# A change to a kernel

A Trainium2 kernel in Tile. Each change is traced through the code before it is run; then its result is given, and at the end why.

## The inputs

From the reference program:

~~~python
D_MODEL = 1024
BATCH = 1
SEQ = 1024
DEPTH = 1
D_CONV = D_MODEL
CONV_A_WIDTH = 3
EXPAND = 2
D_INNER = EXPAND * D_MODEL
HEAD_DIM = 64
N_HEADS = D_INNER // HEAD_DIM
N_GROUPS = 4
D_STATE = 128
SSD_CONV_WIDTH = 4
CHUNK = 128
D_XBC = D_INNER + 2 * N_GROUPS * D_STATE
D_FF = 2816
FFN_CONV_WIDTH = 3
N_IN = 2 * D_MODEL + 3 * D_CONV + D_INNER + D_XBC + N_HEADS
EPS = 1e-5
DT_MIN = 1e-3
DT_MAX = 1e-1
kernel_name = "hybrid_shortconv_ssd_gated_merge_convffn"
_drawn_inputs = setup_inputs
def setup_inputs(seed: int = 0) -> dict:
    key = jax.random.key(seed)
    ks = jax.random.split(key, 24)
    f32 = jnp.float32
    def nrm(k, shape, scale):
        return jax.random.normal(k, shape, f32) * scale
    dt0 = jnp.exp(jax.random.uniform(ks[9], (DEPTH, N_HEADS), f32)
                  * (np.log(DT_MAX) - np.log(DT_MIN)) + np.log(DT_MIN))
    dt_bias = dt0 + jnp.log(-jnp.expm1(-dt0))
    return {
        "x": nrm(ks[0], (BATCH, SEQ, D_MODEL), 1.0),
        "norm_mix_w": 1.0 + nrm(ks[1], (DEPTH, D_MODEL), 0.02),
        "w_in": nrm(ks[2], (DEPTH, D_MODEL, N_IN), D_MODEL ** -0.5),
        "conv_a_w": nrm(ks[3], (DEPTH, CONV_A_WIDTH, D_CONV), CONV_A_WIDTH ** -0.5),
        "w_a_out": nrm(ks[4], (DEPTH, D_CONV, D_MODEL), D_CONV ** -0.5),
        "ssd_conv_w": nrm(ks[5], (DEPTH, SSD_CONV_WIDTH, D_XBC), SSD_CONV_WIDTH ** -0.5),
        "ssd_conv_b": nrm(ks[6], (DEPTH, D_XBC), 0.02),
        "dt_bias": dt_bias,
        "a_log": jnp.log(jax.random.uniform(ks[7], (DEPTH, N_HEADS), f32, 1.0, 16.0)),
        "d_skip": 1.0 + nrm(ks[8], (DEPTH, N_HEADS), 0.02),
        "ssd_norm_w": 1.0 + nrm(ks[10], (DEPTH, D_INNER), 0.02),
        "w_s_out": nrm(ks[11], (DEPTH, D_INNER, D_MODEL), D_INNER ** -0.5),
        "w_o": nrm(ks[12], (DEPTH, D_MODEL, D_MODEL), D_MODEL ** -0.5),
        "norm_ffn_w": 1.0 + nrm(ks[13], (DEPTH, D_MODEL), 0.02),
        "w_up": nrm(ks[14], (DEPTH, D_MODEL, 2 * D_FF), D_MODEL ** -0.5),
        "ffn_conv_w": nrm(ks[15], (DEPTH, FFN_CONV_WIDTH, D_FF), FFN_CONV_WIDTH ** -0.5),
        "ffn_conv_b": nrm(ks[16], (DEPTH, D_FF), 0.02),
        "w_down": nrm(ks[17], (DEPTH, D_FF, D_MODEL), D_FF ** -0.5),
        "final_norm_w": 1.0 + nrm(ks[18], (D_MODEL,), 0.02),
    }
def setup_inputs(seed=0):
    import zlib
    import numpy as np
    out = dict(_drawn_inputs(seed))
    spreads = {}
    factors = {'ssd_conv_b': 4.161,
     'd_skip': 8.0,
     'ssd_norm_w': 5.981,
     'norm_ffn_w': 4.302,
     'ffn_conv_b': 6.617,
     'final_norm_w': 2.902}
    for name, (base, spread) in spreads.items():
        noise = np.random.default_rng([zlib.crc32(name.encode()), seed]).standard_normal(out[name].shape)
        drawn = base * np.exp(spread * noise) if base else spread * noise
        out[name] = __import__('jax').numpy.asarray(drawn.astype(out[name].dtype))
    for name, factor in factors.items():
        out[name] = (out[name] * factor).astype(out[name].dtype)
    return out
~~~

## The kernel

This version passes the check below. Parts that the changes do not touch are left out, as marked.

~~~python
from contextlib import ExitStack
import concourse.bass as bass
import concourse.tile as tile
from concourse import mybir
from concourse._compat import with_exitstack
from concourse.masks import make_identity
F32 = mybir.dt.float32
F32R = mybir.dt.float32r
AF = mybir.ActivationFunctionType
ALU = mybir.AluOpType
PSUM = bass.MemoryType.PSUM
DRAM = bass.MemoryType.DRAM
P = 128
SEQ = 1024
DM = 1024
HALF = 512
NK = DM // P
NG = 4
NH = 32
HG = NH // NG
HD = 64
DFF = 2816
NFF = DFF // P
KF = NFF // 2
NCH = SEQ // P
EPS = 1e-5
GA, GS, BA, CA, VA, ZZ, XB, BB, CB = 0, 8, 16, 24, 32, 40, 56, 72, 76
NIN = 80 * P
NRAW, NW, NWX, NBIG, NB4, NC2, NT2, NROW = 3, 11, 4, 14, 3, 6, 3, 6
LO_DVE = ("t1", "b22")
NWAT = 1
BEFORE = (
    ("xb", 16), ("z", 0), ("xb", 18), ("z", 2), ("xb", 20), ("xb", 22), ("xb", 0), ("xb", 2),
)
BESIDE = (
    ("xb", 4), ("z", 4), ("xb", 6), ("z", 6), ("ca", 0), ("ca", 1), ("ba", 0),
    ("xb", 8), ("z", 8), ("xb", 10), ("z", 10), ("ca", 2), ("ca", 3), ("ba", 2),
    ("xb", 12), ("z", 12), ("xb", 14), ("z", 14), ("ca", 4), ("ca", 5), ("ba", 4),
    ("ca", 6), ("ca", 7), ("ba", 6), ("gs", 0), ("gs", 2), ("gs", 4), ("gs", 6), ("ga", 6),
)
D0, DSTEP = 11, 6
STAGES = LOAD_M, LOAD_IN, DECAY, TRANS, LOAD_Z, DIAG, SQUARES, NORM = -9, -8, -6, -4, -3, 0, 3, 6
AHEAD = 300
LATE, LATE4, FIN4 = 2, 4, 2
def f32(ap):
    return ap.bitcast(F32)
@with_exitstack
def tile_block(
    ctx: ExitStack,
    tc: tile.TileContext,
    x: bass.AP,
# ... lines 52 to 71 left out
):
    nc = tc.nc
    pe, dve, act, pool, sp = nc.tensor, nc.vector, nc.scalar, nc.gpsimd, nc.sync
    def mkpool(name, bufs, **kw):
        return ctx.enter_context(tc.tile_pool(name=name, bufs=bufs, **kw))
    cst = mkpool("cst", 1)
    wp = mkpool("wp", 1)
    big = mkpool("big", 1)
    scr = mkpool("scr", 1)
# ... lines 81 to 83 left out
    scm = mixer.enter_context(tc.tile_pool(name="scm", bufs=1))
    cur = {"b4": scm, "n": NB4}
    def big_tile(name, dt=F32, shape=(P, 4, HALF)):
        return big.tile(list(shape), dt, tag="big", name=name, bufs=NBIG)
    def s4(name):
        return scr.tile([P, SEQ + 4], F32, tag="s4", name=name, bufs=3)
    def b4(name, shape=(P, SEQ)):
        return cur["b4"].tile(list(shape), F32, tag="b4", name=name, bufs=cur["n"])
    def extra_tile(name, dt=F32, shape=(P, 4, HALF)):
        return cur["x"].tile(list(shape), dt, tag="x", name=name, bufs=4)
    def c2(name, dt=F32):
        return scr.tile([P, HALF], dt, tag="c2", name=name, bufs=NC2)
    def t2(name):
        return scr.tile([P, HALF], F32, tag="t2", name=name, bufs=NT2)
    def w2(name, tag="w", dt=F32R):
        return wp.tile([P, HALF], dt, tag=tag, name=name, bufs=NW if tag == "w" else NWX)
    def row(name, w=2 * P):
        return cur["row"].tile([P, w], F32, tag="row", name=name, bufs=NROW)
    def tiny(name, w=1):
        return scr.tile([P, w], F32, tag="tiny", name=name, bufs=12)
    def mm_tile(name):
        return psm.tile([P, HALF], F32, tag="mm", name=name)
    def sd_tile(name):
        return psm.tile([P, HALF], F32, tag="sd", name=name)
    def const(shape, name, src=None):
        t = cst.tile(shape, F32, name=name)
        if src is not None:
            sp.dma_start(t, src)
        return t
    def split(v, hi, lo, eng=None):
        act.copy(hi, v)
        (eng or pool).tensor_tensor(lo, v, f32(hi), op=ALU.subtract)
    def wsplit(v, name, eng=None, tag="w"):
        hi, lo = w2(f"h_{name}", tag), w2(f"l_{name}", tag)
        split(v, hi, lo, eng)
        return hi, lo
    def load(src, name, pool=None):
        raw = (pool or wp).tile([P, 1024], F32, tag="raw", name=f"raw_{name}", bufs=2 if pool else NRAW)
        sp.dma_start(raw, src)
        return raw
    ident = const([P, P], "ident")
    make_identity(nc, ident)
    nhalf = const([P, 1], "nhalf")
    dve.memset(nhalf, -0.5)
    epsc = const([P, 1], "epsc")
    dve.memset(epsc, EPS)
    pows = []
    def rms_rows(src, wb, name, dst, junk=None):
        ss = tiny(f"ss_{name}")
        act.activation(dst if junk is None else junk, src, AF.Square, accum_out=ss)
        rs = tiny(f"rs_{name}")
        dve.tensor_scalar(rs, ss, 1.0 / DM, EPS, op0=ALU.mult, op1=ALU.add)
        r = tiny(f"r_{name}")
        pows.append(pool.tensor_tensor(r, rs, nhalf, op=ALU.pow))
        dve.scalar_tensor_tensor(dst, src, r, wb, op0=ALU.mult, op1=ALU.mult)
    def transposed(v, name, f=sd_tile):
        pts = []
        for q in range(2):
            pt = (sd_tile, f)[q](f"pt{q}_{name}")
            for k in range(4):
                kk = 4 * q + k
                pe.transpose(pt[:, k * P : (k + 1) * P], v[:, kk * P : (kk + 1) * P], ident)
            pts.append(pt.rearrange("p (k t) -> p k t", k=4))
        return pts
    COMBOS = ("a11", "a12", "a22", "s1", "s2", "s3", "s4")
    def operand(name, first=True):
        names = COMBOS[:2] if first else COMBOS[2:]
        return {
            c: (big_tile(f"{name}{c}h", F32R), big_tile(f"{name}{c}l", F32R)) for c in names
        }
    def fill_first(A, v, t, name):
        ts = slice(t * P, (t + 1) * P)
        for pt, c in zip(transposed(v, name), ("a11", "a12")):
            split(pt, A[c][0][:, :, ts], A[c][1][:, :, ts], dve)
    def fill_second(A, vts, name):
        pts, sls, sm = [], [], []
        for v, t in vts:
            pts.append(transposed(v, f"{name}{t}", mm_tile))
            sls.append(slice(t * P, (t + 1) * P))
        def piece(nm, i, f):
            return f(f"{nm}_{name}{vts[i][1]}").rearrange("p (k t) -> p k t", k=4)
        def wx(nm):
            return w2(nm, "wx", F32)
        def put(c, i, val, eng=dve):
            split(val, A[c][0][:, :, sls[i]], A[c][1][:, :, sls[i]], eng)
        def whole(c, i, f):
            o = piece(c, i, f)
            hi, lo = (f32(t[:, :, sls[i]]) for t in A[c])
            pool.tensor_tensor(o, hi, lo, op=ALU.add)
            return o
        both = range(len(vts))
        a11 = [whole("a11", i, c2) for i in both]
        s1 = [piece("s1", i, c2) for i in both]
        for i in both:
            act.copy(s1[i], pts[i][1])
            dve.tensor_tensor(s1[i], s1[i], pts[i][0], op=ALU.add)
            put("s1", i, s1[i])
        s3 = [piece("s3", i, wx) for i in both]
        for i in both:
            dve.tensor_tensor(s1[i], s1[i], a11[i], op=ALU.subtract)
            put("s2", i, s1[i])
            dve.tensor_tensor(s3[i], a11[i], pts[i][0], op=ALU.subtract)
        a12 = [whole("a12", i, wx) for i in both]
        for i in both:
            put("s3", i, s3[i], pool)
            put("a22", i, pts[i][1])
        for i in both:
            dve.tensor_tensor(a12[i], a12[i], s1[i], op=ALU.subtract)
            put("s4", i, a12[i])
    def product(ps, c, w, start=True, stop=True):
        hi, lo = (t.rearrange("p (k c) -> p k c", k=4) for t in w)
        n = 0
        for wt, ct in ((hi, c[0]), (hi, c[1]), (lo, c[0])):
            for k in range(4):
                pe.matmul(
                    ps, wt[:, k, :], ct[:, k, :],
                    start=(start and n == 0), stop=(stop and n == 11),
                )
                n += 1
    class Pair:
        def __init__(self, A, src1, src2, name, pool=None):
            self.A, self.src2, self.name = A, src2, name
            self.r1 = load(src1, f"1{name}", pool)
        def prod(self, c, v, nm, f=mm_tile):
            name = self.name
            ps = f(f"p{nm}{name}")
            eng = dve if nm in LO_DVE else pool
            tag = "wx" if nm in ("t4", "b22") else "w"
            product(ps, self.A[c], wsplit(v, f"{nm}{name}", eng, tag))
            tick()
            return ps
        def first(self, d1, late=False):
            self.d1 = d1
            p = self.prod("a11", self.r1[:, :HALF], "b11")
            self.m1 = c2(f"m1{self.name}")
            act.copy(self.m1, p)
            p = self.prod("a12", self.r1[:, HALF:], "b21")
            dve.tensor_tensor(d1[:, :HALF], self.m1, p, op=ALU.add)
            if not late:
                self.operands()
        def operands(self):
            name, b11 = self.name, self.r1[:, :HALF]
            self.r2 = load(self.src2, f"2{name}")
            self.t1, self.t2 = t2(f"t1{name}"), t2(f"t2{name}")
            pool.tensor_tensor(self.t1, self.r2[:, :HALF], b11, op=ALU.subtract)
            pool.tensor_tensor(self.t2, self.r2[:, HALF:], self.t1, op=ALU.subtract)
        def second(self, d2):
            name, m1, d1 = self.name, self.m1, self.d1
            b21, t1, tb = self.r1[:, HALF:], self.t1, self.t2
            b12, b22 = self.r2[:, :HALF], self.r2[:, HALF:]
            p5 = self.prod("s1", t1, "t1", sd_tile)
            p = self.prod("s2", tb, "t2")
            u2 = c2(f"u2{name}")
            dve.tensor_tensor(u2, m1, p, op=ALU.add)
            t3 = t2(f"t3{name}")
            pool.tensor_tensor(t3, b22, b12, op=ALU.subtract)
            p = self.prod("s3", t3, "t3")
            u3 = c2(f"u3{name}")
            dve.tensor_tensor(u3, u2, p, op=ALU.add)
            dve.tensor_tensor(u2, u2, p5, op=ALU.add)
            dve.tensor_tensor(d2[:, HALF:], u3, p5, op=ALU.add)
            pool.tensor_tensor(tb, tb, b21, op=ALU.subtract)
            p = self.prod("a22", tb, "t4", sd_tile)
            dve.tensor_tensor(d1[:, HALF:], u3, p, op=ALU.subtract)
            p = self.prod("s4", b22, "b22", sd_tile)
            dve.tensor_tensor(d2[:, :HALF], u2, p, op=ALU.add)
    def pair(A, src1, src2, name, d1, d2):
        p = Pair(A, src1, src2, name)
        p.first(d1)
        p.second(d2)
    slots, clock = {}, [None]
    def tick():
        if clock[0] is not None:
            clock[0] += 1
            for f in slots.pop(clock[0], ()):
                f()
    xd_ = [dram.tile([P, 10, SEQ], F32, name=f"ssd_in{g}") for g in range(NG)]
    tad = dram.tile([P, NK, SEQ], F32, name="tad")
    gad = dram.tile([P, NK, SEQ], F32, name="gad")
    gsd = dram.tile([P, NK, SEQ], F32, name="gsd")
    mad = dram.tile([P, NK, SEQ], F32, name="mad")
    acd = dram.tile([2, P, P], F32, name="acd")
    yd, rd = {}, {}
    for g in range(NG):
        for hf in range(2):
            yd[g, hf] = dram.tile([P, 4, HALF], F32, name=f"yd{g}{hf}")
            rd[g, hf] = dram.tile([HALF], F32, name=f"rd{g}{hf}")
    ead = dram.tile([2, P, P], F32, name="ead")
    ced = dram.tile([P, 2], F32, name="ced")
    hd = dram.tile([NCH, P, DM], F32, name="hd")
    gd = dram.tile([NFF, P, SEQ], F32, name="gd")
    s3d = dram.tile([KF, P, HALF], F32, name="s3d")
    s21d = dram.tile([KF, P, SEQ], F32, name="s21d")
    s4d = dram.tile([KF, P, HALF], F32, name="s4d")
    td = dram.tile([KF, 4, P, HALF], F32, name="td")
    halves = [slice(0, HALF), slice(HALF, SEQ)]
    QT = 2 * P
    zeros = const([P, 4], "zeros")
    dve.memset(zeros, 0.0)
    nw = s4("nw_mix")[:, :DM]
    xs = []
    for t in range(0, NCH, 2):
        xt = big_tile(f"x{t}", shape=(P, 2, DM))
        for i in range(2):
            sp.dma_start(xt[:, i, :], x[(t + i) * P : (t + i + 1) * P, :])
            xs.append(xt[:, i, :])
            if t + i == NWAT:
                sp.dma_start(nw, norm_mix_w.unsqueeze(0).to_broadcast([P, DM]))
    U = operand("u")
    def u_norm(t):
        rms_rows(xs[t], nw, f"x{t}", xs[t], s4(f"sq{t}")[:, :DM])
    for t in range(4):
        u_norm(t)
        fill_first(U, xs[t], t, f"u{t}")
    rows_ = ExitStack()
    tk = scm.tile([P, 3, 2, 4, NH], F32, name="tk")
    cdb = scm.tile([P, 4, NH, 2], F32, name="cdb")
    tri = scm.tile([P, P], F32, name="tri")
# ... lines 302 to 306 left out
    cur["row"] = rows_.enter_context(tc.tile_pool(name="rowp", bufs=1))
    dt_ps = sd_tile("ps_dt")[:, :QT]
    dt_n = 0
    def dt_weights(v, nm):
        res = []
        for k in range(0, 4, 2):
            hi, lo = (
                w2(f"wdt{nm}{k}{s}")[:, : 2 * 224].rearrange("p (k c) -> p k c", k=2)
                for s in "hl"
            )
            for t in (hi, lo):
                dve.tensor_copy(
                    t, zeros[:, :2].unsqueeze(2).to_broadcast([P, 2, 224])
                )
            split(v[:, k : k + 2, :], hi[:, :, 96:128], lo[:, :, 96:128], dve)
            res.append((hi, lo))
        return res
    def dt_add(w, c, qs):
        nonlocal dt_n
        for q in qs:
            ts = slice((q % 2) * QT, (q % 2 + 1) * QT)
            for wi, ci in ((0, 0), (0, 1), (1, 0)):
                for k in range(4):
                    pe.matmul(
                        dt_ps, w[k // 2][wi][:, k % 2, 96 - 32 * q : 224 - 32 * q],
                        U[c][ci][:, k, ts], start=(dt_n == 0), stop=(dt_n == 95),
                    )
                    dt_n += 1
    wdt = row("wdt").rearrange("p (k c) -> p k c", k=NK)
    sp.dma_start(wdt, w_dt)
    dt1 = dt_weights(wdt[:, :4, :], "1")
    dt_add(dt1, "a11", (0, 1))
    dt2 = dt_weights(wdt[:, 4:, :], "2")
    dt_add(dt2, "a12", (0, 1))
    wdf = row("wdf").rearrange("p (k c) -> p k c", k=NK)[:, :4, :]
    pool.tensor_tensor(wdf, wdt[:, 4:, :], wdt[:, :4, :], op=ALU.subtract)
    head = []
    U.update(operand("u", False))
    for j in range(0, 4, 2):
        for t in (4 + j, 5 + j):
            u_norm(t)
        fill_second(U, [(xs[t], t - 4) for t in (4 + j, 5 + j)], "u")
        p = Pair(U, w_in[GA + j], w_in[GA + j + 1], f"g{GA + j}", cur["row"])
        p.first(b4(f"gt{j}"), True)
        head.append(p)
    p = Pair(U, w_in[GA + 4], w_in[GA + 5], f"g{GA + 4}")
    p.first(s4("gt4")[:, :SEQ], True)
    head.append(p)
    head[0].operands()
    dt_add(dt1, "s1", (2, 3))
    dt3 = dt_weights(wdf, "3")
# ... lines 358 to 362 left out
    act.activation(nega, nega, AF.Exp)
    dve.tensor_scalar(nega, nega, -1.0, None, op0=ALU.mult)
    caw = const([P, NK, 3], "caw", conv_a_w)
    fcw = const([P, NFF, 3], "fcw", ffn_conv_w)
# ... lines 367 to 370 left out
    dve.memset(ones, 1.0)
    def decays(ps):
        zt = row("zt")
        dve.tensor_scalar(zt, ps, dtb, None, op0=ALU.add)
        ee = row("ee")
        act.activation(ee, zt, AF.Abs)
        act.activation(ee, ee, AF.Exp, scale=-1.0)
        s1 = row("s1")
        dve.tensor_scalar(s1, ee, 2.0, None, op0=ALU.add)
        dve.reciprocal(s1, s1)
        dve.tensor_tensor(s1, ee, s1, op=ALU.mult)
        s2 = ee
        dve.tensor_tensor(s2, s1, s1, op=ALU.mult)
        pp = row("pp")
        dve.tensor_scalar(pp, s2, 1.0 / 15, None, op0=ALU.mult)
        for k in (13, 11, 9, 7, 5, 3):
            dve.scalar_tensor_tensor(pp, pp, 1.0 / k, s2, op0=ALU.add, op1=ALU.mult)
        dve.scalar_tensor_tensor(pp, pp, 1.0, s1, op0=ALU.add, op1=ALU.mult)
        dve.tensor_scalar(zt, zt, 0.0, None, op0=ALU.max)
        dtv = s1
        dve.scalar_tensor_tensor(dtv, pp, 2.0, zt, op0=ALU.mult, op1=ALU.add)
        la = zt
        dve.tensor_scalar(la, dtv, nega, None, op0=ALU.mult)
        ac = s2
        for c in range(2):
            cs = slice(c * P, (c + 1) * P)
            dve.tensor_tensor_scan(
                ac[:, cs], ones, la[:, cs], 0.0, op0=ALU.mult, op1=ALU.add
            )
        na = pp
        dve.tensor_scalar(na, ac, -1.0, None, op0=ALU.mult)
        for c in range(2):
            sp.dma_start(acd[c], na[:, c * P : (c + 1) * P])
        ac3 = ac.rearrange("h (c l) -> h c l", c=2)
        ea = row("ea")
        act.activation(ea, ac, AF.Exp)
        for c in range(2):
            sp.dma_start(ead[c], ea[:, c * P : (c + 1) * P])
        dd = la
        dve.tensor_tensor(
            dd.rearrange("h (c l) -> h c l", c=2),
            ac3[:, :, P - 1 : P].to_broadcast([P, 2, P]), ac3, op=ALU.subtract,
        )
        act.activation(dd, dd, AF.Exp)
# ... lines 415 to 418 left out
        sp.dma_start(
            cdb.rearrange("p q h c -> p (q h c)"),
            ced.rearrange("q c -> (q c)").unsqueeze(0).to_broadcast([P, 2 * P]),
        )
        tkf = tk.rearrange("p a c q h -> p (a c q h)")
        for b, arrs in enumerate(((ac, dtv), (dd,))):
            w = len(arrs) * QT
            pt = sd_tile(f"tkp{b}")[:, :w]
            for a, arr in enumerate(arrs):
                for c in range(2):
# ... lines 429 to 431 left out
    def ssd_slot(t):
        return (t // 4, t % 4) if t < 16 else ((t - 16) % 4, 4 + (t - 16) // 4)
    def taps(cv, ci, w, b):
        n = w.shape[1]
        act.activation(
            cv, ci[:, n - 1 : n - 1 + SEQ], AF.Identity, scale=w[:, n - 1 : n], bias=b
        )
        for j in range(n - 1):
            dve.scalar_tensor_tensor(
                cv, ci[:, j : j + SEQ], w[:, j : j + 1], cv, op0=ALU.mult, op1=ALU.add
            )
    def conv4(ci, t):
        cv = b4(f"cv{t}")
        taps(cv, ci, scw[:, t, :], scb[:, t : t + 1])
        act.activation(cv, cv, AF.Silu)
        g, slot = ssd_slot(t)
        act.dma_start(xd_[g][:, slot, :], cv)
    def xbc_pair(t):
        cis = [s4(f"xbc{t + i}") for i in range(2)]
        for ci in cis:
            pool.memset(ci[:, 0:3], 0.0)
        d = [ci[:, 3 : 3 + SEQ] for ci in cis]
        pair(U, w_in[XB + t], w_in[XB + t + 1], f"xb{t}", *d)
        for i in range(2):
            conv4(cis[i], t + i)
    def z_pair(t):
        zs = [b4(f"z{t + i}") for i in range(2)]
        pair(U, w_in[ZZ + t], w_in[ZZ + t + 1], f"z{t}", *zs)
        for i, z in enumerate(zs):
            act.activation(z, z, AF.Silu)
            act.dma_start(xd_[(t + i) // 4][:, 6 + (t + i) % 4, :], z)
    taken = {}
    def ca_pair(i):
        cc = b4(f"cc{i}")
        pr = s4(f"pr{i}")
        pool.memset(pr[:, 0:2], 0.0)
        pv = pr[:, 2 : 2 + SEQ]
        pair(U, w_in[CA + i], w_in[VA + i], f"cv{i}", cc, pv)
        dve.tensor_tensor(pv, pv, cc, op=ALU.mult)
        dve.tensor_scalar(cc, pv, caw[:, i, 2:3], None, op0=ALU.mult)
        for j in range(2):
            dve.scalar_tensor_tensor(
                cc, pr[:, j : j + SEQ], caw[:, i, j : j + 1], cc, op0=ALU.mult, op1=ALU.add
            )
        taken[i] = cc
    def ba_pair(i0):
        bs = [s4(f"ba{i0 + i}")[:, :SEQ] for i in range(2)]
        pair(U, w_in[BA + i0], w_in[BA + i0 + 1], f"ba{i0}", *bs)
        for i in range(2):
            cc = taken.pop(i0 + i)
            dve.tensor_tensor(cc, cc, bs[i], op=ALU.mult)
            sp.dma_start(tad[:, i0 + i, :], cc)
    def gate_pair(b, dst, j):
        gt = [b4(f"gt{b + j + i}") for i in range(2)]
        pair(U, w_in[b + j], w_in[b + j + 1], f"g{b + j}", *gt)
        gates_done(gt, dst, j)
    def gates_done(gts, dst, j):
        for i, gt in enumerate(gts):
            act.activation(gt, gt, AF.Tanh, scale=0.5)
            act.dma_start(dst[:, j + i, :], gt)
# ... lines 492 to 495 left out
        p.second(d2)
        gates_done((p.d1, d2), gad, 2 * i)
    decays(dt_ps)
    rows_.close()
    ssp = mixer.enter_context(tc.tile_pool(name="ssp", bufs=1))
    def heads(t):
        return t.rearrange("p (h d) -> p h d", h=HG)
    def tiles(t):
        return t.rearrange("p (j l) -> p j l", j=4)
    states, stats = {}, {}
    def ssd_chunk(s):
        g, c = divmod(s, NCH)
        nm = f"{g}_{c}"
        q, cc = c // 2, c % 2
        hsl = slice(g * HG, (g + 1) * HG)
        ts = slice(c * P, (c + 1) * P)
        hts = slice((c % 4) * P, (c % 4 + 1) * P)
        hq = slice(q * NH + g * HG, q * NH + (g + 1) * HG)
        m = ssp.tile([P, HG, P], F32, tag="m", name=f"m{nm}", bufs=2)
        act.dma_start(m, acd[cc, hq].unsqueeze(0).to_broadcast([P, HG, P]))
        yield
        inp = ssp.tile([P, 6, P], F32, tag="in", name=f"in{nm}", bufs=2)
        sp.dma_start(inp, xd_[g][:, 0:6, ts])
        xt, bt, ct = inp[:, 0:4, :], inp[:, 4, :], inp[:, 5, :]
        yield
        for h in range(HG):
            a = tk[:, 0, cc, q, g * HG + h : g * HG + h + 1]
            act.activation(m[:, h, :], m[:, h, :], AF.Relu, bias=a)
        act.activation(m, m, AF.Exp, scale=-1.0)
        yield
        px = sd_tile(f"px{nm}")
        for j in range(4):
            pe.transpose(px[:, j * P : (j + 1) * P], xt[:, j, :], ident)
        pb = sd_tile(f"pb{nm}")[:, :P]
        pe.transpose(pb, bt, ident)
        pc = sd_tile(f"pc{nm}")[:, :P]
        pe.matmul(pc, bt, ct, start=True, stop=True)
        xd = c2(f"xd{nm}")
        dve.tensor_tensor(
            heads(xd), heads(px),
            tk[:, 1, cc, q, hsl].unsqueeze(2).to_broadcast([P, HG, HD]), op=ALU.mult,
        )
        xe = c2(f"xe{nm}")
        for h in range(HG):
            hc = slice(h * HD, (h + 1) * HD)
            act.activation(
                xe[:, hc], px[:, hc], AF.Copy,
                scale=tk[:, 2, cc, q, g * HG + h : g * HG + h + 1],
            )
        pool.tensor_tensor(
            xt, xt, dsk[:, 4 * g : 4 * g + 4].unsqueeze(2).to_broadcast([P, 4, P]), op=ALU.mult,
        )
        bk = ssp.tile([P, P], F32, tag="bk", name=f"bk{nm}", bufs=1)
        act.copy(bk, pb)
        cb = ssp.tile([P, P], F32, tag="cb", name=f"cb{nm}", bufs=1)
        dve.tensor_tensor(cb, pc, tri, op=ALU.mult)
        dve.tensor_tensor(m, m, cb.unsqueeze(1).to_broadcast([P, HG, P]), op=ALU.mult)
        yield
        eb = c2(f"eb{nm}")
        if c > 0:
            for i in range(2):
                act.dma_start(
                    tiles(eb)[i * HD : (i + 1) * HD],
                    ead[cc, hq.start + i : hq.stop : 2].unsqueeze(0).to_broadcast([HD, 4, P]),
                )
        zt = ssp.tile([P, 4, P], F32, tag="z", name=f"zt{nm}", bufs=1)
        act.dma_start(zt, xd_[g][:, 6:10, ts])
        yield
        st = states.get(g)
        pd = sd_tile(f"pd{nm}")
        for h in range(HG):
            i, j = h % 2, h // 2
            pe.matmul(
                pd[i * HD : (i + 1) * HD, j * P : (j + 1) * P],
                xd[:, h * HD : (h + 1) * HD], m[:, h, :], start=True, stop=True,
            )
        if st is not None:
            po = sd_tile(f"po{nm}")
            for j in range(4):
                pe.matmul(
                    po[:, j * P : (j + 1) * P], st[:, j * P : (j + 1) * P], ct,
                    start=True, stop=True,
                )
        if c < NCH - 1:
            pst = sd_tile(f"pst{nm}")
            pe.matmul(pst, bk, xe, start=True, stop=True)
        if st is not None and c < NCH - 1:
            pool.tensor_tensor(
                heads(st), heads(st),
                cdb[:, q, hsl, cc : cc + 1].to_broadcast([P, HG, HD]), op=ALU.mult,
            )
        dve.tensor_tensor(xt, xt, tiles(pd), op=ALU.add)
        if st is not None:
            dve.tensor_tensor(eb, po, eb, op=ALU.mult)
            pool.tensor_tensor(xt, xt, tiles(eb), op=ALU.add)
        if c < NCH - 1:
            if st is None:
                st = ssp.tile([P, HALF], F32, tag="st", name=f"st{g}", bufs=1)
                act.copy(st, pst)
                states[g] = st
            else:
                dve.tensor_tensor(st, st, pst, op=ALU.add)
        dve.tensor_tensor(xt, xt, zt, op=ALU.mult)
        yield
        sq = eb
        act.activation(sq, xt.rearrange("p j l -> p (j l)"), AF.Square)
        act.dma_start(yd[g, c // 4][:, :, hts], xt)
        dve.tensor_tensor(sq[:, : 2 * P], sq[:, : 2 * P], sq[:, 2 * P :], op=ALU.add)
        sums = ssp.tile([P, P], F32, tag="ss", name=f"ss{nm}", bufs=1)
        dve.tensor_tensor(sums, sq[:, :P], sq[:, P : 2 * P], op=ALU.add)
        yield
        pn = sd_tile(f"pn{nm}")[:, :1]
        pe.matmul(pn, sums, ones[:, :1], start=True, stop=True)
        rs = tiny(f"yss{nm}")
        dve.tensor_scalar(rs, pn, 1.0 / HALF, EPS, op0=ALU.mult, op1=ALU.add)
        if c % 4 == 0:
            stats[g, c // 4] = tiny(f"yr{nm}", 4)
        r = stats[g, c // 4]
        pool.tensor_tensor(r[:, c % 4 : c % 4 + 1], rs, nhalf, op=ALU.pow)
        if c % 4 == 3:
            sp.dma_start(rd[g, c // 4].rearrange("(c p) -> p c", c=4), r)
        yield
    def at(n, f):
        slots.setdefault(n, []).append(f)
    NS = NG * NCH
    for s in range(NS):
        d = D0 + DSTEP * s
        ch = ssd_chunk(s)
        for o in STAGES:
            at(d + o, lambda ch=ch: next(ch))
    def run(kind, i):
        if kind == "xb":
            xbc_pair(i)
        elif kind == "z":
            z_pair(i)
        elif kind == "ca":
            ca_pair(i)
        elif kind == "ba":
            ba_pair(i)
        else:
            gate_pair(*((GA, gad) if kind == "ga" else (GS, gsd)), i)
    for item in BEFORE:
        run(*item)
# ... lines 639 to 641 left out
    while slots:
        tick()
    clock[0] = None
    mixer.close()
    late = ExitStack()
    cur["x"] = late.enter_context(tc.tile_pool(name="scx", bufs=1))
    def sub(o, p, q, eng=dve):
        eng.tensor_tensor(o, p, q, op=ALU.subtract)
    def add(o, p, q, eng=dve):
        eng.tensor_tensor(o, p, q, op=ALU.add)
    def w_sums(k):
        r, r2 = (s4(f"wd{f}{k}")[:, :SEQ] for f in range(2))
        for f, t in enumerate((r, r2)):
            sp.dma_start(t, w_down[f * KF + k])
        b11, b12 = (r[:, h] for h in halves)
        b21, b22 = (r2[:, h] for h in halves)
        sub(b11, b12, b11)
        sub(b12, b22, b12, pool)
        sub(b22, b22, b11)
        sub(b21, b22, b21, pool)
        for i, t in enumerate((b11, b22, b12, b21)):
            sp.dma_start(td[k, i], t)
    def ta_half(hf, res):
        for q in range(2):
            new = extra_tile if hf and q else big_tile
            hi, lo = new(f"tah{hf}{q}", F32R), new(f"tal{hf}{q}", F32R)
            res.append((hi, lo))
            for k in range(0, 4, 2):
                raw = load(
                    tad[:, 4 * q + k : 4 * q + k + 2, hf * HALF : (hf + 1) * HALF],
                    f"ta{hf}{q}{k}",
                ).rearrange("p (k t) -> p k t", k=2)
                split(raw, hi[:, k : k + 2, :], lo[:, k : k + 2, :], dve)
                yield
    def y_a(hf, ta, beside):
        sl = halves[hf]
        for j in range(NK):
            raw = load(w_a_out[j], f"wa{hf}{j}")
            ps = mm_tile(f"ya{hf}{j}")
            for q in range(2):
                w = wsplit(raw[:, halves[q]], f"wa{hf}{j}{q}", pool if q else dve)
                product(ps, ta[q], w, start=q == 0, stop=q == 1)
            gh = t2(f"ga{hf}{j}")
            sp.dma_start(gh, gad[:, j, sl])
            dve.scalar_tensor_tensor(gh, gh, 1.0, ps, op0=ALU.add, op1=ALU.mult)
            sp.dma_start(mad[:, j, sl], gh)
            beside(j)
    def y_half(hf, res):
        for g in range(NG):
            rb = c2(f"rb{hf}{g}")
            sp.dma_start(
                rb,
                rd[g, hf].unsqueeze(0).to_broadcast([P, HALF]),
            )
            hi, lo = big_tile(f"yh{hf}{g}", F32R), big_tile(f"yl{hf}{g}", F32R)
            res.append((hi, lo))
            yt = (extra_tile if hf else big_tile)(f"y{hf}{g}")
            sp.dma_start(yt, yd[g, hf])
            for j in range(0, 4, 2):
                raw = yt[:, j : j + 2, :]
                for i in range(2):
# ... lines 703 to 705 left out
                    )
                split(raw, hi[:, j : j + 2, :], lo[:, j : j + 2, :], dve)
                yield
    def s_out(hf, ys, beside):
        sl = halves[hf]
        mg = []
        for q in range(2):
            new = extra_tile if hf and q else big_tile
            mg.append((new(f"mh{hf}{q}", F32R), new(f"ml{hf}{q}", F32R)))
        for j in range(NK):
            ps = mm_tile(f"so{hf}{j}")
            for kk in range(2):
                raw = load(w_s_out[kk * NK + j], f"ws{hf}{j}{kk}")
                for i in range(2):
                    g = 2 * kk + i
                    w = wsplit(raw[:, halves[i]], f"ws{hf}{j}{g}", pool if i else dve)
                    product(ps, ys[g], w, start=g == 0, stop=g == NG - 1)
            gs, ma = c2(f"gs{hf}{j}"), c2(f"ma{hf}{j}")
            sp.dma_start(gs, gsd[:, j, sl])
            sp.dma_start(ma, mad[:, j, sl])
            dve.scalar_tensor_tensor(gs, gs, 1.0, ps, op0=ALU.add, op1=ALU.mult)
            dve.tensor_tensor(gs, gs, ma, op=ALU.add)
            hi, lo = mg[j // 4]
            split(gs, hi[:, j % 4, :], lo[:, j % 4, :])
            beside(j)
        return mg
    hs = {}
    nwf = s4("nw_ffn")[:, :DM]
    sp.dma_start(nwf, norm_ffn_w.unsqueeze(0).to_broadcast([P, DM]))
    def out_proj(mg, t0, nt, parts=(0, 1)):
        for n in parts:
            ns = slice(n * HALF, (n + 1) * HALF)
            pss = [(sd_tile if n == 1 and nt == 4 else mm_tile)(f"wo{n}{t0 + t}") for t in range(nt)]
            for kp in range(4):
                raw = load(w_o[4 * n + kp], f"wo{n}{t0}{kp}")
                ws = [
                    wsplit(
                        raw[:, i * HALF : (i + 1) * HALF], f"wo{n}{t0}{kp}{i}",
                        dve if i == 1 else pool,
# ... lines 745 to 760 left out
    def load_x(hf):
        for tp in range(2):
            t0 = 4 * hf + 2 * tp
            ht = extra_tile(f"h{t0}", shape=(P, 2, DM))
            sp.dma_start(ht, x[t0 * P : (t0 + 2) * P, :].rearrange("(t p) c -> p t c", t=2))
            hs[t0], hs[t0 + 1] = ht[:, 0, :], ht[:, 1, :]
# ... lines 767 to 779 left out
    def all_sums():
        for k in range(KF):
            w_sums(k)
            yield
    def beside(*gens):
        return lambda j: [next(g, None) for g in gens]
    sums = all_sums()
    ta0, ta1, ys0, ys1 = [], [], [], []
    for _ in ta_half(0, ta0):
# ... lines 789 to 796 left out
    def fill_beside(j):
        if j % 2 == 0:
            fill_first(V, v_norm(j // 2), j // 2, f"v{j // 2}")
    V = operand("v")
# ... lines 801 to 809 left out
    def ffn_first(i, late=False):
        cis[i] = ci = s4(f"fci{i}")
        pool.memset(ci[:, 0:2], 0.0)
        ffn[i] = Pair(V, w_up[i], w_up[NFF + i], f"up{i}")
        ffn[i].first(ci[:, 2 : 2 + SEQ], late)
# ... lines 815 to 822 left out
    cur.update(b4=scf, n=NB4 + 1)
    def side(name, src):
        t = scf.tile([P, SEQ], F32, tag="side", name=name, bufs=2)
        sp.dma_start(t, src)
        return t
# ... lines 828 to 856 left out
    sp.dma_start(nwo, final_norm_w.unsqueeze(0).to_broadcast([P, DM]))
    def mms(ps, t, k, aa, bb):
        ts = slice(t * P, (t + 1) * P)
        pe.matmul(ps, aa[0][:, ts], bb[0], start=k == 0, stop=False)
        pe.matmul(ps, aa[0][:, ts], bb[1], start=False, stop=False)
        pe.matmul(ps, aa[1][:, ts], bb[0], start=False, stop=k == KF - 1)
    def operands(name, srcs):
        n = 2 * len(srcs)
        hi = big_tile(f"{name}h", F32R, (P, n, HALF))
        lo = big_tile(f"{name}l", F32R, (P, n, HALF))
        for j, pr in enumerate(srcs):
            raw = wp.tile([P, 2, HALF], F32, tag="raw", name=f"{name}r{j}", bufs=NRAW)
            for x in range(2):
                sp.dma_start(raw[:, x, :], pr[x])
            js = slice(2 * j, 2 * j + 2)
            act.copy(hi[:, js, :], raw)
            if j == 0:
                sub(lo[:, js, :], raw, f32(hi[:, js, :]))
            else:
                for x, eng in ((0, dve), (1, pool)):
                    sub(lo[:, 2 * j + x, :], raw[:, x, :], f32(hi[:, 2 * j + x, :]), eng)
        return [
            tuple((hi[:, j + x, :], lo[:, j + x, :]) for x in range(2)) for j in range(0, n, 2)
        ]
    def sweep(name, srcs, nprod, late, done, ahead, beside=None):
        banks = [
            [f(f"{name}{i}{t}") for i, f in zip(range(nprod), (mm_tile, sd_tile))]
            for t in range(4)
        ]
        held = []
# ... lines 887 to 902 left out
    def rows_pair(t0):
        rt = big_tile(f"r{t0}", shape=(P, 2, DM))
        sp.dma_start(rt, hd[t0 : t0 + 2].rearrange("t p c -> p t c"))
        return [rt[:, 0, :], rt[:, 1, :]]
    sums = {}
    def norm_part(t, n, o):
        sums[t, n] = ss = tiny(f"os{t}{n}")
        act.activation(o, rows[t][:, halves[n]], AF.Square, accum_out=ss)
    def finish(t, o):
        norm_part(t, 1, o)
        rs = tiny(f"ors{t}")
        add(rs, sums[t, 0], sums[t, 1])
        dve.tensor_scalar(rs, rs, 1.0 / DM, EPS, op0=ALU.mult, op1=ALU.add)
        r = tiny(f"or{t}")
        pool.tensor_tensor(r, rs, nhalf, op=ALU.pow)
        return r
    def wd(f, k, n):
        return w_down[f * KF + k][:, halves[n]]
    def ga(f, k, h):
        return gd[f * KF + k][:, halves[h]]
    rows = []
    def srcs1(k):
        return (ga(0, k, 0), wd(0, k, 0)), (s3d[k], td[k, 2])
    def done1(t, q1, q7):
        if t == 0:
            for t0 in range(0, NCH, 2):
                rows.extend(rows_pair(t0))
        m = c2(f"dm1{t}")
        act.copy(m, q1)
        for cs in halves:
            add(rows[t][:, cs], rows[t][:, cs], q1)
        add(m, m, q7)
        for cs in halves:
            add(rows[4 + t][:, cs], rows[4 + t][:, cs], m, pool)
    sweep("d1", srcs1, 2, LATE, done1, AHEAD)
    def srcs2(k):
        return (s21d[k][:, halves[0]], td[k, 1]), (s21d[k][:, halves[1]], td[k, 0])
    def done2(t, q6, q5):
        m, o = c2(f"dm2{t}"), rows[4 + t]
        act.copy(m, q6)
        add(o[:, :HALF], o[:, :HALF], q6)
        add(m, m, q5)
        for oo in (rows[t][:, HALF:], o[:, HALF:]):
            add(oo, oo, m, pool)
    sweep("d2", srcs2, 2, LATE, done2, AHEAD)
    def srcs3(k):
        return (ga(1, k, 1), td[k, 3]), (ga(1, k, 0), wd(1, k, 0))
    def done3(t, q4, q2):
        o, o1 = rows[4 + t], rows[t][:, :HALF]
        sub(o[:, :HALF], o[:, :HALF], q4)
        add(o1, o1, q2)
        norm_part(t, 0, q2)
        pool.tensor_tensor(o1, o1, nwo[:, :HALF], op=ALU.mult)
    sweep("d3", srcs3, 2, LATE, done3, AHEAD)
    def srcs4(k):
        return ((s4d[k], wd(1, k, 1)),)
    def finish_second(k):
        t = k - FIN4
        if 0 <= t < 4:
            norm_part(4 + t, 0, c2(f"sq0{t}"))
            r, o = finish(4 + t, c2(f"sq1{t}")), rows[4 + t]
            dve.scalar_tensor_tensor(o, o, r, nwo, op0=ALU.mult, op1=ALU.mult)
            sp.dma_start(out[(4 + t) * P : (5 + t) * P, :], o)
    def done4(t, q3):
        o1, o2 = (rows[t][:, cs] for cs in halves)
        add(o2, o2, q3)
        r = finish(t, q3)
        act.activation(o1, o1, AF.Copy, scale=r)
        dve.scalar_tensor_tensor(o2, o2, r, nwo[:, HALF:], op0=ALU.mult, op1=ALU.mult)
        for cs in halves:
            sp.dma_start(out[t * P : (t + 1) * P, cs], rows[t][:, cs])
    sweep("d4", srcs4, 1, LATE4, done4, AHEAD, beside=finish_second)
def layout(inputs):
    import numpy as np
    def cols(w, kk, n):
        k, m = w.shape
        w = w.reshape(k // (P * kk), kk, P, m // n, n)
        return np.ascontiguousarray(w.transpose(0, 3, 2, 1, 4)).reshape(-1, P, kk * n)
    a = {k: np.asarray(v) for k, v in inputs.items()}
    w_in = a["w_in"][0]
    def chan(w):
        return np.ascontiguousarray(w.reshape(w.shape[0], -1, P).transpose(2, 1, 0))
    return {
# ... lines 986 to 993 left out
        "dt_bias": np.tile(a["dt_bias"][0], 4)[:, None],
        "a_log": np.tile(a["a_log"][0], 4)[:, None],
# ... lines 996 to 1006 left out
def kernel(**inputs):
# ... lines 1008 to 1014 left out
    for name, a in layout(inputs).items():
        a = np.ascontiguousarray(a)
        arrays[f"in_{name}"] = a
        args.append(
            nc.dram_tensor(f"in_{name}", a.shape, mybir.dt.from_np(a.dtype), kind="ExternalInput").ap()
        )
    args.append(nc.dram_tensor("out_0", (SEQ, DM), F32, kind="ExternalOutput").ap())
# ... lines 1022 to 1026 left out
~~~

## The check

Each version is built for the chip and then run in the instruction-level simulator with its race detector on. The run must end, and the outputs must be finite and agree with the reference within bounds. A version can fail by a data race, a semaphore race, a deadlock, NaN or inf, wrong values, a read of memory that it has not written, or a refusal by the build. The simulator fills memory that was never written with NaN and refuses most reads of bytes that still belong to an earlier tile. Tile gives a tile its slot at its first write; tiles of one tag take their slots in the order in which the code first writes them, while other ready work may be reordered; a deadlock over slots is found when the kernel is built.

## Change 1, to the kernel above

~~~diff
--- before.py
+++ after.py
@@ -26,7 +26,7 @@
 EPS = 1e-5
 GA, GS, BA, CA, VA, ZZ, XB, BB, CB = 0, 8, 16, 24, 32, 40, 56, 72, 76
 NIN = 80 * P
-NRAW, NW, NWX, NBIG, NB4, NC2, NT2, NROW = 3, 11, 4, 14, 3, 6, 3, 6
+NRAW, NW, NBIG, NB4, NC2, NT2, NROW = 3, 13, 14, 3, 6, 3, 6
 LO_DVE = ("t1", "b22")
 NWAT = 1
 BEFORE = (
@@ -39,7 +39,7 @@
     ("ca", 6), ("ca", 7), ("ba", 6), ("gs", 0), ("gs", 2), ("gs", 4), ("gs", 6), ("ga", 6),
 )
 D0, DSTEP = 11, 6
-STAGES = LOAD_M, LOAD_IN, DECAY, TRANS, LOAD_Z, DIAG, SQUARES, NORM = -9, -8, -6, -4, -3, 0, 3, 6
+STAGES = LOAD_M, LOAD_IN, DECAY, TRANS, LOAD_Z, DIAG, SQUARES, NORM = -9, -9, -6, -4, -3, 0, 3, 6
 AHEAD = 300
 LATE, LATE4, FIN4 = 2, 4, 2
 def f32(ap):
@@ -95,8 +95,8 @@
         return scr.tile([P, HALF], dt, tag="c2", name=name, bufs=NC2)
     def t2(name):
         return scr.tile([P, HALF], F32, tag="t2", name=name, bufs=NT2)
-    def w2(name, tag="w", dt=F32R):
-        return wp.tile([P, HALF], dt, tag=tag, name=name, bufs=NW if tag == "w" else NWX)
+    def w2(name, dt=F32R):
+        return wp.tile([P, HALF], dt, tag="w", name=name, bufs=NW)
     def row(name, w=2 * P):
         return cur["row"].tile([P, w], F32, tag="row", name=name, bufs=NROW)
     def tiny(name, w=1):
@@ -113,14 +113,15 @@
     def split(v, hi, lo, eng=None):
         act.copy(hi, v)
         (eng or pool).tensor_tensor(lo, v, f32(hi), op=ALU.subtract)
-    def wsplit(v, name, eng=None, tag="w"):
-        hi, lo = w2(f"h_{name}", tag), w2(f"l_{name}", tag)
+    def wsplit(v, name, eng=None):
+        hi, lo = w2(f"h_{name}"), w2(f"l_{name}")
         split(v, hi, lo, eng)
         return hi, lo
     def load(src, name, pool=None):
         raw = (pool or wp).tile([P, 1024], F32, tag="raw", name=f"raw_{name}", bufs=2 if pool else NRAW)
         sp.dma_start(raw, src)
         return raw
+    halves = [slice(0, HALF), slice(HALF, SEQ)]
     ident = const([P, P], "ident")
     make_identity(nc, ident)
     nhalf = const([P, 1], "nhalf")
@@ -155,35 +156,37 @@
         ts = slice(t * P, (t + 1) * P)
         for pt, c in zip(transposed(v, name), ("a11", "a12")):
             split(pt, A[c][0][:, :, ts], A[c][1][:, :, ts], dve)
-    def fill_second(A, vts, name):
+    def fill_second(A, vts, name, own=None):
         pts, sls, sm = [], [], []
         for v, t in vts:
             pts.append(transposed(v, f"{name}{t}", mm_tile))
             sls.append(slice(t * P, (t + 1) * P))
         def piece(nm, i, f):
             return f(f"{nm}_{name}{vts[i][1]}").rearrange("p (k t) -> p k t", k=4)
-        def wx(nm):
-            return w2(nm, "wx", F32)
+        def spare(i, n):
+            t = vts[i][0][:, halves[n]] if own is None else own.tile(
+                [P, HALF], F32, tag="own", name=f"own{n}_{name}{vts[i][1]}", bufs=4
+            )
+            return t.rearrange("p (k t) -> p k t", k=4)
         def put(c, i, val, eng=dve):
             split(val, A[c][0][:, :, sls[i]], A[c][1][:, :, sls[i]], eng)
-        def whole(c, i, f):
-            o = piece(c, i, f)
+        def whole(c, i, o):
             hi, lo = (f32(t[:, :, sls[i]]) for t in A[c])
             pool.tensor_tensor(o, hi, lo, op=ALU.add)
             return o
         both = range(len(vts))
-        a11 = [whole("a11", i, c2) for i in both]
+        a11 = [whole("a11", i, piece("a11", i, c2)) for i in both]
         s1 = [piece("s1", i, c2) for i in both]
         for i in both:
             act.copy(s1[i], pts[i][1])
             dve.tensor_tensor(s1[i], s1[i], pts[i][0], op=ALU.add)
             put("s1", i, s1[i])
-        s3 = [piece("s3", i, wx) for i in both]
+        s3 = [spare(i, 0) for i in both]
         for i in both:
             dve.tensor_tensor(s1[i], s1[i], a11[i], op=ALU.subtract)
             put("s2", i, s1[i])
             dve.tensor_tensor(s3[i], a11[i], pts[i][0], op=ALU.subtract)
-        a12 = [whole("a12", i, wx) for i in both]
+        a12 = [whole("a12", i, spare(i, 1)) for i in both]
         for i in both:
             put("s3", i, s3[i], pool)
             put("a22", i, pts[i][1])
@@ -208,8 +211,7 @@
             name = self.name
             ps = f(f"p{nm}{name}")
             eng = dve if nm in LO_DVE else pool
-            tag = "wx" if nm in ("t4", "b22") else "w"
-            product(ps, self.A[c], wsplit(v, f"{nm}{name}", eng, tag))
+            product(ps, self.A[c], wsplit(v, f"{nm}{name}", eng))
             tick()
             return ps
         def first(self, d1, late=False):
@@ -224,20 +226,21 @@
         def operands(self):
             name, b11 = self.name, self.r1[:, :HALF]
             self.r2 = load(self.src2, f"2{name}")
-            self.t1, self.t2 = t2(f"t1{name}"), t2(f"t2{name}")
+            self.t1, self.t2, self.t3 = (t2(f"t{i}{name}") for i in (1, 2, 3))
             pool.tensor_tensor(self.t1, self.r2[:, :HALF], b11, op=ALU.subtract)
             pool.tensor_tensor(self.t2, self.r2[:, HALF:], self.t1, op=ALU.subtract)
+            pool.tensor_tensor(
+                self.t3, self.r2[:, HALF:], self.r2[:, :HALF], op=ALU.subtract
+            )
         def second(self, d2):
             name, m1, d1 = self.name, self.m1, self.d1
             b21, t1, tb = self.r1[:, HALF:], self.t1, self.t2
-            b12, b22 = self.r2[:, :HALF], self.r2[:, HALF:]
+            b22 = self.r2[:, HALF:]
             p5 = self.prod("s1", t1, "t1", sd_tile)
             p = self.prod("s2", tb, "t2")
             u2 = c2(f"u2{name}")
             dve.tensor_tensor(u2, m1, p, op=ALU.add)
-            t3 = t2(f"t3{name}")
-            pool.tensor_tensor(t3, b22, b12, op=ALU.subtract)
-            p = self.prod("s3", t3, "t3")
+            p = self.prod("s3", self.t3, "t3")
             u3 = c2(f"u3{name}")
             dve.tensor_tensor(u3, u2, p, op=ALU.add)
             dve.tensor_tensor(u2, u2, p5, op=ALU.add)
@@ -276,7 +279,6 @@
     s21d = dram.tile([KF, P, SEQ], F32, name="s21d")
     s4d = dram.tile([KF, P, HALF], F32, name="s4d")
     td = dram.tile([KF, 4, P, HALF], F32, name="td")
-    halves = [slice(0, HALF), slice(HALF, SEQ)]
     QT = 2 * P
     zeros = const([P, 4], "zeros")
     dve.memset(zeros, 0.0)
@@ -345,7 +347,7 @@
     for j in range(0, 4, 2):
         for t in (4 + j, 5 + j):
             u_norm(t)
-        fill_second(U, [(xs[t], t - 4) for t in (4 + j, 5 + j)], "u")
+        fill_second(U, [(xs[t], t - 4) for t in (4 + j, 5 + j)], "u", cur["row"])
         p = Pair(U, w_in[GA + j], w_in[GA + j + 1], f"g{GA + j}", cur["row"])
         p.first(b4(f"gt{j}"), True)
         head.append(p)
@@ -502,7 +504,7 @@
         return t.rearrange("p (h d) -> p h d", h=HG)
     def tiles(t):
         return t.rearrange("p (j l) -> p j l", j=4)
-    states, stats = {}, {}
+    states, decayed, stats = {}, {}, {}
     def ssd_chunk(s):
         g, c = divmod(s, NCH)
         nm = f"{g}_{c}"
@@ -515,7 +517,7 @@
         act.dma_start(m, acd[cc, hq].unsqueeze(0).to_broadcast([P, HG, P]))
         yield
         inp = ssp.tile([P, 6, P], F32, tag="in", name=f"in{nm}", bufs=2)
-        sp.dma_start(inp, xd_[g][:, 0:6, ts])
+        act.dma_start(inp, xd_[g][:, 0:6, ts])
         xt, bt, ct = inp[:, 0:4, :], inp[:, 4, :], inp[:, 5, :]
         yield
         for h in range(HG):
@@ -526,9 +528,9 @@
         px = sd_tile(f"px{nm}")
         for j in range(4):
             pe.transpose(px[:, j * P : (j + 1) * P], xt[:, j, :], ident)
-        pb = sd_tile(f"pb{nm}")[:, :P]
+        pbc = sd_tile(f"pb{nm}")
+        pb, pc = pbc[:, :P], pbc[:, P : 2 * P]
         pe.transpose(pb, bt, ident)
-        pc = sd_tile(f"pc{nm}")[:, :P]
         pe.matmul(pc, bt, ct, start=True, stop=True)
         xd = c2(f"xd{nm}")
         dve.tensor_tensor(
@@ -558,7 +560,7 @@
                     tiles(eb)[i * HD : (i + 1) * HD],
                     ead[cc, hq.start + i : hq.stop : 2].unsqueeze(0).to_broadcast([HD, 4, P]),
                 )
-        zt = ssp.tile([P, 4, P], F32, tag="z", name=f"zt{nm}", bufs=1)
+        zt = ssp.tile([P, 4, P], F32, tag="z", name=f"zt{nm}", bufs=2)
         act.dma_start(zt, xd_[g][:, 6:10, ts])
         yield
         st = states.get(g)
@@ -579,27 +581,28 @@
         if c < NCH - 1:
             pst = sd_tile(f"pst{nm}")
             pe.matmul(pst, bk, xe, start=True, stop=True)
-        if st is not None and c < NCH - 1:
-            pool.tensor_tensor(
-                heads(st), heads(st),
-                cdb[:, q, hsl, cc : cc + 1].to_broadcast([P, HG, HD]), op=ALU.mult,
-            )
         dve.tensor_tensor(xt, xt, tiles(pd), op=ALU.add)
         if st is not None:
             dve.tensor_tensor(eb, po, eb, op=ALU.mult)
             pool.tensor_tensor(xt, xt, tiles(eb), op=ALU.add)
         if c < NCH - 1:
             if st is None:
-                st = ssp.tile([P, HALF], F32, tag="st", name=f"st{g}", bufs=1)
+                st = states[g] = ssp.tile([P, HALF], F32, tag="st", name=f"st{g}", bufs=1)
                 act.copy(st, pst)
-                states[g] = st
             else:
-                dve.tensor_tensor(st, st, pst, op=ALU.add)
-        dve.tensor_tensor(xt, xt, zt, op=ALU.mult)
+                dve.tensor_tensor(st, decayed[g], pst, op=ALU.add)
+        if c < NCH - 2:
+            q1, c1 = (c + 1) // 2, (c + 1) % 2
+            decayed[g] = sn = ssp.tile([P, HALF], F32, tag="sn", name=f"sn{nm}", bufs=1)
+            pool.tensor_tensor(
+                heads(sn), heads(st),
+                cdb[:, q1, hsl, c1 : c1 + 1].to_broadcast([P, HG, HD]), op=ALU.mult,
+            )
+        dve.tensor_tensor(zt, xt, zt, op=ALU.mult)
         yield
         sq = eb
-        act.activation(sq, xt.rearrange("p j l -> p (j l)"), AF.Square)
-        act.dma_start(yd[g, c // 4][:, :, hts], xt)
+        act.activation(sq, zt.rearrange("p j l -> p (j l)"), AF.Square)
+        act.dma_start(yd[g, c // 4][:, :, hts], zt)
         dve.tensor_tensor(sq[:, : 2 * P], sq[:, : 2 * P], sq[:, 2 * P :], op=ALU.add)
         sums = ssp.tile([P, P], F32, tag="ss", name=f"ss{nm}", bufs=1)
         dve.tensor_tensor(sums, sq[:, :P], sq[:, P : 2 * P], op=ALU.add)
~~~

### Trace

1. The diff in order.
- Constants: `NWX` goes; `NW` 11 to 13; `LOAD_IN` -8 to -9.
- `w2`/`wsplit`: the `tag` parameter goes, leaving only tag "w".
- `halves` is defined earlier.
- `fill_second`: s3 and a12 scratch moves from "wx" to `spare`, either "own" (4 x 2 KiB in `cur["row"]`) or the input rows themselves.
- `prod`: t4 and b22 weights use "w".
- `operands`/`second`: t3 is computed in `operands`.
- The U call passes `cur["row"]`.
- `ssd_chunk`: `inp` loads on the ACT queue; pb and pc share one "sd" bank; "z" gets 2 buffers; the decay is computed a chunk ahead into "sn"; the z product lands in `zt`.

2. Names. `w2(name, dt=F32R)` now takes dt second. Printed callers: `w2(f"wdt{nm}{k}{s}")` and `wsplit`'s two one-argument calls. `y_a`, `s_out` and `out_proj` pass a third argument only as an engine. Both branches of `spare` see `halves`, bound before `fill_second` runs. Names hold in the printed lines.

3. Space, per partition. wp: "w" +2 x 2 KiB, "wx" -4 x 2 KiB, so -4096 bytes. ssp: "z" +2048, "sn" +2048, so +4096. While ssp is open the net is 0. rowp gains 8192: row 6 KiB, raw 8 KiB, own 8 KiB make 22 KiB. rowp closes by `rows_.close()` before ssp opens. ssp is m 8, in 6, bk 0.5, cb 0.5, z 4, st 2, sn 2, ss 0.5 = 23.5 KiB, above rowp's 22. The earlier peak was 19.5 + 4 KiB of wp, the same 23.5. No growth at the peak; later phases have 4 KiB more.

4. Can "own" or "big" jam in the U phase? Call j=0 first writes own0 for t=0,1 (`dve.tensor_tensor(s3[i], ...)`), then own1 for t=0,1: four tiles, four slots. Call j=2 needs those four released; the last reader is `put("s4", ...)`. That put needs s4h and s4l, the last two of 14 U tiles in tag "big" (14 slots), so x4 and x6 must be free. x6's last readers are the transposes of rows 6 and 7, which open call j=2 and need only `u_norm` and PSUM tiles, no "own" slot. Tile may run that ready work ahead of the waiting put. So the chain is u_norm(6,7), transposes, x6 released, put s4, own released: no cycle. Using xs itself as scratch would have tied x6 to its own put, and `own=cur["row"]` is what avoids that.

5. For V, `own` is None, so `vts[i][0][:, halves[0]]` is overwritten by s3 and `halves[1]` by a12. Who still reads v? The transposes read all 1024 columns first, and Tile orders the write after them. `rows_pair` later takes the residual from `hd`, not from v. `v_norm` and the V call are partly left out, so v's storage and any later read of it cannot be settled. Width is right: `transposed` reads 8 x 128 columns. Halves 0 and 1 are disjoint, so s3 survives a12.

6. Arithmetic in `fill_second`: s3 = a11 - pts[0] and a12 = a12 - s1 are unchanged; only the target differs. Pool instructions touch `hi`, `lo`, `o` and s3, all SBUF, as the Trainium skill's PSUM page requires of GpSimd. The DVE s3 instruction has one PSUM input.

7. Tag "t2" has 3 slots. A pair now writes t1, t2, t3 in `operands`. t1 is read by its split and by the t2 subtract, t3 by its split, t2 by the t2 split, the in-place `tb` update and the t4 split. The next pair's three wait only on those. If some `operands` is traced before an earlier pair's `second`, all three older tiles are already written, and their readers need nothing from the newer pair's `operands`. Values hold.

8. Tag "w" with 13. dt1 holds four across the head pairs and dt2 four more until its a12 adds; that leaves at least five during the overlap. Each `prod` needs two and frees them after 12 matmuls. No product depends on a later one's weights.

9. Stages. First chunk d=11: LOAD_M and LOAD_IN are both at tick 2, appended in order, so `next(ch)` runs twice in order. Is the data traced by then? Each pair takes 7 ticks. Lines 639 to 641 are left out; with BESIDE counted from zero, xb6 ends at tick 21, and group 1 (s=8, d=59) loads at 50. Group 2 (d=107) loads at 98; xb10 ends at 70. Group 3 (d=155) loads at 146; xb14 ends at 119. B and C rows (xb 16 to 22) and group 0's x rows (xb 0 and 2) come in BEFORE. Writes precede reads with several ticks to spare.

10. "in" has 2 slots: chunk s loads at d-9; chunk s-2 sits at d-12. Formerly xt was read until SQUARES, now at d-9 too. The new lines `dve.tensor_tensor(zt, xt, zt)` and `dma_start(..., zt)` end xt's life at DIAG, d-12. The earlier load therefore waits only on work already traced. On the ACT queue it waits for that DVE instruction, whose own z load was issued earlier.

11. "z": chunk s writes at d-3 and ends at SQUARES, d+3. Chunk s+1 loads at d+3, after s in the list, and has the second slot. Shapes: `zt` is [P,4,P], flattened to 512 for the square, and matches `yd[...][:, :, hts]`. The output aliases in1 element for element.

12. PSUM sharing: the transpose writes columns 0 to 127 and the `pc` matmul 128 to 255 of one bank. The Trainium skill's PSUM page says `first_mm` clears bits, not data, so pb survives; neither output accumulates later. ACT reads pb while DVE reads pc, and that page makes read against read a collision. Both are one tile, `pbc`, and Tile's bank tracker serializes same-bank pairs of two engines within a tensor, including the matmul write against ACT's read. The "sd" demand falls by one.

13. State. c=0: st = pst, sn = st x cdb[chunk 1] (q1=0, c1=1). c=1: po reads st, then st = sn + pst, then sn uses cdb[chunk 2] (1,0). c=5: sn for chunk 6 (3,0). c=6: st = sn + pst, no new sn (6 < 6 is false). c=7: po only. Each chunk formerly multiplied by its own cdb, so the values agree. "sn" has one slot: sn(c) is written after the add that reads sn(c-1). The overwrite of st follows po's matmuls in trace order, so it is ordered.

14. Nothing certain was found. The riskiest new access is the scratch written over v's rows, partly unseen; the printed closers are the transposes traced first and `rows_pair` reading `hd`. The "own"/"big" chain is second, closed by x6 depending on transposes alone. The forecast is that this version passes, with a slot deadlock the likeliest alternative.

Verdict before the run: it passes the check (chance of passing: 84 in 100).

### Result

The version passed the check.

## Why change 1 passed

A near version deadlocked:

~~~text
DeadlockException: Deadlock detected!
Tile fci3_12602 (needed by I-12603, InstMemset from kernel.py::813) is waiting for a slot of tag 's4' of pool 'scr' (bufs=3); all of that tag's slots are held by fci0_12081, fci1_12187, fci2_12449.
Tile raw_1up2_12451 (needed by I-12452, InstDMACopy from kernel.py::122) is waiting for a slot of tag 'raw' of pool 'wp' (bufs=3); all of that tag's slots are held by raw_1up1_12189, raw_2up0_12122, raw_2up1_12228.
Tile t3up0_12126 (needed by I-12276, InstTensorTensor from kernel.py::240) is waiting for a slot of tag 't2' of pool 'scr' (bufs=3); all of that tag's slots are held by t1up1_12230, t2up0_12125, t2up1_12231.
[cut]
~~~

From that version to this one:

~~~diff
--- before.py
+++ after.py
@@ -230,13 +230,15 @@
             pool.tensor_tensor(self.t1, self.r2[:, :HALF], b11, op=ALU.subtract)
             pool.tensor_tensor(self.t2, self.r2[:, HALF:], self.t1, op=ALU.subtract)
+            pool.tensor_tensor(
+                self.t3, self.r2[:, HALF:], self.r2[:, :HALF], op=ALU.subtract
+            )
         def second(self, d2):
             name, m1, d1 = self.name, self.m1, self.d1
             b21, t1, tb = self.r1[:, HALF:], self.t1, self.t2
-            b12, b22 = self.r2[:, :HALF], self.r2[:, HALF:]
+            b22 = self.r2[:, HALF:]
             p5 = self.prod("s1", t1, "t1", sd_tile)
             p = self.prod("s2", tb, "t2")
             u2 = c2(f"u2{name}")
             dve.tensor_tensor(u2, m1, p, op=ALU.add)
-            pool.tensor_tensor(self.t3, b22, b12, op=ALU.subtract)
             p = self.prod("s3", self.t3, "t3")
             u3 = c2(f"u3{name}")
~~~

The place to break is tag "t2", with 3 slots. The code now creates `self.t3` in `operands`. The rule, from the check, is that a tile takes its slot at its first write, in the order the code writes a tag's tiles. In the near version that write stood in `second`, after the t2 product. The message shows t1up1 and t2up1 ahead of it: slots held by t1up1_12230, t2up0_12125 and t2up1_12231, with t3up0_12126 waiting.

t2up0 is `tb`. It is released only after the split for t4, and t4's weights now share tag "w" behind t3's, which need t3up0. t1up1 and t2up1 wait for the later pair's `second`. Nothing frees a slot; the 's4' and 'raw' waits likely follow from this.

Writing t3 inside `operands` puts t3up0 before t1up1, so the older pair always has all three tiles.

The kernel before the change also wrote t3 in `second`. What protected it was likely `tag = "wx" if nm in ("t4", "b22")`: t4's weights did not queue behind t3's, so `tb` could be split early and free its slot. Change 1 removes that tag, so the early write now carries the protection. That link is read from the code; no message states it.

On a chip. No chip run of this version is shown, and a pass in the simulator leaves that open.

The trace in hindsight. Step 7 decided it: with the later pair's `operands` traced first, "all three older tiles are already written". The near message confirms that this order occurs in the FFN pairs, whose loop is left out. The trace did not connect the loss of "wx" in step 8 with this tag, and step 14 ranked the scratch over v's rows and the "own" chain above it. Step 5 rested on the left-out `v_norm` and V call, and step 9 on the left-out start of the clock; the pass settles both for the simulator only, together with the build's acceptance of the slots in steps 4, 8, 10 and 11.

To carry over. When a tile's first write moves, or two operands' weights come to share one tag, list the tag's first writes across interleaved pairs and check that the oldest pair can finish with the slots it then holds.
